# A change to a kernel

A Trainium2 kernel in raw Bass. Each change is traced through the code before it is run; then its result is given, and at the end why.

## The inputs

From the reference program:

~~~python
D_MODEL = 1024
BATCH = 1
SEQ = 256
DEPTH = 2
GRID_W = 64
CTX_LEN = 256
N_EVEN = (DEPTH + 1) // 2
N_ODD = DEPTH // 2
HEAD_DIM = 64
ATTN_HEADS = 8
KV_HEADS = 2
GQA_GROUP = ATTN_HEADS // KV_HEADS
WINDOW = 128
ATTN_BLOCK = 128
ROPE_BASE = 10000.0
GMLP_GROUPS = 8
GMLP_DIM = 64
CHUNK = 128
Q_W = ATTN_HEADS * HEAD_DIM
KV_W = KV_HEADS * HEAD_DIM
A_W = GMLP_GROUPS * GMLP_DIM
IN_W = Q_W + 2 * KV_W + 2 * A_W
MIX_W = Q_W + A_W
POOL_WINDOWS = (2, 4, 8, 16)
POOL_GROUPS = 4
POOL_DIM = D_MODEL // POOL_GROUPS
PEER_HEADS = 8
PEER_NKEYS = 128
PEER_EXPERTS = PEER_NKEYS * PEER_NKEYS
PEER_TOPK = 16
PEER_DKEY = 256
PEER_DHALF = PEER_DKEY // 2
PEER_BLOCK = 128
N_MOD = 6
EPS = 1e-6
DEPTH_2 = 1
NSA_HEADS = 8
NSA_KV_GROUPS = 2
NSA_HEADS_PER_GROUP = NSA_HEADS // NSA_KV_GROUPS
NSA_HEAD_DIM = 64
CMP_BLOCK = 32
CMP_STRIDE = 16
CMP_RATIO = CMP_BLOCK // CMP_STRIDE
CMP_HIDDEN = 256
SLC_BLOCK = 64
SLC_TOPK = 16
WINDOW_2 = 512
Q_BLOCK = 128
GLA_HEADS = 4
GLA_KEY_DIM = 64
def setup_inputs(seed=0):
    out = dict(first_inputs(seed))
    for name, value in second_inputs(seed + 1).items():
        if name != "x":
            out[name + "_2"] = value
    return out
def setup_inputs(seed=0):
    import zlib
    import numpy as np
    out = dict(_drawn_inputs(seed))
    spreads = {}
    factors = {'attn_sink': 8.0,
     'gmlp_b_s': 3.473,
     'pool_scale': 3.291,
     'cmp_pos_k_2': 64.0,
     'cmp_b1_k_2': 64.0,
     'cmp_b2_k_2': 64.0,
     'cmp_pos_v_2': 31.231,
     'cmp_b1_v_2': 28.04,
     'cmp_b2_v_2': 28.212,
     'gla_norm_g_2': 7.335,
     'b_grp_2': 28.96,
     'b_exp_2': 14.339,
     'g_final_2': 8.439,
     'cmp_w1_k_2': 3.696,
     'cmp_w2_k_2': 3.507,
     'g_ffn_2': 4.641}
    for name, (base, spread) in spreads.items():
        noise = np.random.default_rng([zlib.crc32(name.encode()), seed]).standard_normal(out[name].shape)
        drawn = base * np.exp(spread * noise) if base else spread * noise
        out[name] = __import__('jax').numpy.asarray(drawn.astype(out[name].dtype))
    for name, factor in factors.items():
        out[name] = (out[name] * factor).astype(out[name].dtype)
    return out
~~~

## The kernel

This version passes the check below. Parts that the changes do not touch are left out, as marked.

~~~python
from contextlib import ExitStack
import concourse.bass as bass
import numpy as np
from concourse import mybir
F32 = mybir.dt.float32
U32 = mybir.dt.uint32
I32 = mybir.dt.int32
ALU = mybir.AluOpType
ACT = mybir.ActivationFunctionType
AX = mybir.AxisListType.X
P = 128
T = 256
NT = T // P
D = 1024
KT = D // P
NEG = -1e30
EPS = 1e-6
SLOT = 4096
RING = 4
CAP = 64
PICKS = 128
GSLOTS = 8
HEAD = 16
BLOCKS = 16
# ... lines 25 to 37 left out
COL_AT, COL_W = offsets([
    ("c", 8), ("cctx", 8), ("b_a", 2), ("bs", 8), ("posk", 16), ("posv", 16), ("wsT", 1024), ("keysT", 512),
    ("w2k", 128), ("w2v", 128), ("wr", 288), ("wa2", 256)])
ROW_AT, ROW_W = offsets([
    ("sink", 8), ("glag", 512), ("brt", 36), ("b1k", 256), ("b1v", 256), ("b2k", 64), ("b2v", 64)])
# ... lines 43 to 49 stand in the diff
IN_BANK = (4, 5, 6, 4, 3, 3, 3, 3)
SCORE_BANK = [0, 1, 2, 3] + [k % 3 for k in range(12)]
ZC = [(512 * c, min(512, Z_W - 512 * c)) for c in range(10)]
DEALT = {"mod_w_0": CHUNKS_512, "mod_w_1": CHUNKS_512, "attn_in_w": INC, "attn_out_w": CHUNKS_512[0:2],
         "peer_w_q_0": CHUNKS_512[0:4], "peer_w_q_1": CHUNKS_512[0:4], "pool_w": [(0, 256)], "w_in_2": ZC,
# ... lines 55 to 71 stand in the diff
SHADOW = 4
STEPS = 15
# ... lines 74 to 81 left out
PER = 2
GROUPS = PICKS * NT // PER
# ... lines 84 to 87 left out
    return sum(OPERANDS[name] for name in names[:names.index(tag)]) + n
# ... lines 89 to 137 left out
def program(nc, a, out):
    ctx = ExitStack()
    with ctx:
# ... lines 141 to 146 left out
        S = Sems()
        const = sb("const", [P, CONST_W])
        cols = sb("cols", [P, COL_W])
        rows = sb("rows", [P, ROW_W])
# ... lines 151 to 154 left out
        hT = sb("hT", [P, KT, T])
        posi = sb("posi", [P, 3], I32)
        stat = sb("stat", [P, 64])
        ARENA = 20480
        arena = sb("arena", [P, ARENA])
        bank = [ctx.enter_context(nc.psum_tensor(f"bank{i}", [P, 512], F32)) for i in range(8)]
# ... lines 161 to 175 left out
        def cst(name):
            at, n = CONST_AT[name]
            return const[:, at:at + n]
# ... lines 179 to 181 left out
        def rw(name):
            at, n = ROW_AT[name]
            return rows[:, at:at + n]
        ident = cst("ident")
# ... lines 186 to 189 left out
        wr = col("wr").rearrange("p (k n) -> p k n", k=KT)
# ... lines 191 to 249 left out
        def dealt(name, c, k=KT):
            chunks = DEALT[name]
            at = k * sum(n for _, n in chunks[:c])
            return a[name][:, at:at + k * chunks[c][1]].rearrange("p (k n) -> p k n", k=k)
        loads, slots, freed, wat = [], [], [], {}
# ... lines 255 to 260 left out
        def stream(tag, aps, used, places=None):
            wat[tag] = len(loads)
            for c, ap in enumerate(aps):
                enter(ap, used(c), places and places[c])
# ... lines 265 to 288 left out
        stream("late0", [mod_row(8 + c) for c in (8, 9)], lambda i: ("modp", 12 + 8 + i + 1))
        regain(0, 0)
        stream("pool", [dealt("pool_w", 0)], lambda c: ("py_pool", 4))
        stream("wq1", [dealt("peer_w_q_1", c) for c in range(3)], query_used(1))
# ... lines 293 to 299 stand in the diff
        stream("w1v", [dealt("cmp_w1_v_2", 0, 16)], lambda c: ("hid", 1))
        stream("in2_fill", [dealt("w_in_2", c) for c in Z_ORDER[3:8]], lambda i: ("pin2", 2 * i + 8))
# ... lines 302 to 308 stand in the diff
            return wat["wq0_more"] + c - 1 if l == 0 and c else wat[f"wq{l}"] + c
        def row_load(r):
            return wat["rows"] + r if r < 15 else wat["row_last"]
# ... lines 312 to 316 left out
        def slot(i):
            _, k, n = loads[i].shape
            return ring[:, slots[i], 0:k * n].rearrange("p (k n) -> p k n", k=k)
        w_landed = [S[f"w_landed{i}"] for i in range(RING)]
        def wait_weight(eng, i):
            eng.wait_ge(w_landed[slots[i]], 16 * sum(loads[j] is not None and slots[j] == slots[i] for j in range(i + 1)))
# ... lines 323 to 327 left out
        def wait_gathered(eng, l, n):
            eng.wait_ge(S[f"gathered{n % GSLOTS}"], 16 * ((PICKS * NT * l + n) // GSLOTS + 1))
        g_landed = [S[f"g_landed{i}"] for i in range(2)]
        def wait_gain(eng, name):
            i = G_NAMES.index(name)
            eng.wait_ge(g_landed[i % 2], 16 * (i // 2 + 1))
            return gvec[:, i % 2, :]
        mo = Carve(0)
        w_moe = [ring[:, i, :] for i in range(RING)] + [mo(SLOT) for _ in range(2)]
        moe_landed = w_landed + [S[f"moe_landed{i}"] for i in range(RING, 6)]
# ... lines 338 to 341 left out
        cmb = mo(NT, 32)
        mst = mo(16, 36)
        pick = mo(NT, 2, 32)
        chosen = mo(NT, 32)
        place = mo(NT, 34)
        wts = mo(NT, 2)
# ... lines 348 to 356 left out
        PAIRS = 16
# ... lines 358 to 361 left out
        zy = h
# ... lines 363 to 369 left out
        X = Carve(b2.at + 1024)(2, 16, 64)
# ... lines 371 to 413 left out
        def _(sp):
# ... lines 415 to 458 left out
            sp.wait_ge(S["rows_made"], 2)
            sp.dma_start(const[:, band_at:CONST_W], a["const"][:, band_at:CONST_W]).then_inc(S["in_const"], 16)
            load_weights("wq0_last", 1)
            load_weights("late0", 2)
            sp.wait_ge(S["idx_ready"], 9)
# ... lines 464 to 466 left out
            sp.wait_ge(S["up_used"], GROUPS)
            load_weights("pool", 1)
            load_weights("wq1", 3)
            load_weights("wq1_last", 1)
            load_weights("late1", 2)
# ... lines 472 to 482 stand in the diff
            load_gain(7)
            load_weights("in2_last", 2)
# ... lines 485 to 499 stand in the diff
            sp.wait_ge(S["stored"], 16 * NT)
        @block.gpsimd
# ... lines 502 to 525 left out
        def _(act_):
            link = Chain(act_, S["act_chain"])
            def evac(tag, dsts, banks, before=0):
                for k, (dst, src) in enumerate(zip(dsts, banks)):
# ... lines 530 to 533 left out
                    act_.activation(dst, src, ACT.Copy).then_inc(S["operands_ev" if tag in OPERANDS else tag + "_ev"], 1)
            def norm(tag, src, junk):
                for t in range(NT):
                    act_.activation(junk[:, t], src[:, t], ACT.Square, accum_out=stat[:, t:t + 1]).then_inc(S["norm_sum"], 1)
                norm_root(tag)
            def norm_root(tag):
                act_.wait_ge(S["norm_mean"], rooted(tag, 0))
                act_.activation(stat[:, 4:6], stat[:, 2:4], ACT.Sqrt).then_inc(S["norm_root"], 1)
            def tile_sum(src, junk, t):
                act_.activation(junk[:, t], src[:, t], ACT.Square, accum_out=stat[:, t:t + 1]).then_inc(S["norm_sum"], 1)
            def tile_root(tag, t):
                act_.wait_ge(S["norm_mean"], rooted(tag, t))
# ... lines 546 to 556 stand in the diff
            act_.wait_ge(S["in_c"], 16)
            act_.activation(cols[:, 0:16], cols[:, 0:16], ACT.Silu).then_inc(S["silu_c"], 1)
            act_.wait_ge(S["in_ident"], 16)
            root_table()
            def first_out(i):
                act_.wait_ge(S["modp"], i + 1)
                act_.activation(mparts[:, i], bank[i % 2][:, :], ACT.Copy).then_inc(S["modp_ev"], 1)
                act_.wait_ge(S["mod"], i + 1)
                c = FIRST[i]
                act_.activation(flat(mod)[:, 512 * c:512 * c + 512], bank[2 + i % 2][:, :], ACT.Copy).then_inc(S["mod_ev"], 1)
            def context_out(i):
                act_.wait_ge(S["mod"], 4 + i + 1)
                c = FIRST[i]
                act_.activation(flat(modc)[:, 512 * c:512 * c + 512], bank[2 + i % 2][:, :], ACT.Copy).then_inc(S["mod_ev"], 1)
# ... lines 571 to 637 left out
            def peer(l):
# ... lines 639 to 684 left out
                def weigh(j):
                    t, at = PER * j // PICKS, PER * j % PICKS
                    part = act[:, t, at:at + PER]
# ... lines 688 to 694 left out
                    if j >= 2:
                        act_.wait_ge(S["up_used"], GROUPS * l + j - 1)
# ... lines 697 to 699 left out
                for j in range(GROUPS):
# ... lines 701 to 707 left out
                        gate_out(0)
                    if j == 10 or (j % HEAD == 8 and HEAD < j < 7 * HEAD):
# ... lines 710 to 720 stand in the diff
            tile_sum(x, h, 1)
            tile_root("n1_1", 1)
            for k in range(8):
                act_.wait_ge(S["operands"], operand("ppool", 2 * (k // 2) + 2))
                act_.activation(hT[:, k, :], bank[4 + k // 2][:, 256 * (k % 2):256 * (k % 2) + 256], ACT.Copy).then_inc(
# ... lines 726 to 735 stand in the diff
                    c0, width = ZC[c]
                    act_.wait_ge(S["pin2"], n + 1)
                    act_.activation(z[:, t, c0:c0 + width], bank[Z_BANK[n]][:, 0:width], ACT.Copy).then_inc(S["pin2_ev"], 1)
# ... lines 739 to 832 left out
            evac("tgo", [zT[:, :, P * t:P * t + P] for t in range(NT)],
                 [bank[t][:, :].rearrange("p (k t) -> p k t", k=4) for t in range(NT)])
# ... lines 835 to 847 stand in the diff
                def tokens(n):
                    for half in range(2):
                        act_.wait_ge(S["x_sel"], n + 1)
                        act_.activation(xs[:, 4 * half:4 * half + 4].rearrange("p a b -> p (a b)"), bank[half][:, :],
                                        ACT.Copy).then_inc(S["x_sel_ev"], 1)
                tokens(0)
                for i in range(PAIRS):
                    act_.wait_ge(S["moe_g"], 8 * (i + 1))
# ... lines 856 to 877 left out
                tile_root("nf2", t)
        @block.vector
        def _(v):
# ... lines 881 to 886 left out
            def norm(tag, src, dst, scale, shift=None):
                v.wait_ge(S["norm_sum"], normed(tag, NT))
                v.tensor_scalar(stat[:, 2:4], stat[:, 0:2], 1.0 / D, EPS, ALU.mult, ALU.add).then_inc(S["norm_mean"], 1)
                v.wait_ge(S["norm_root"], rooted(tag, 0))
                link(v.reciprocal(stat[:, 6:8], stat[:, 4:6]))
                for t in range(NT):
                    ins = v.scalar_tensor_tensor(out=dst[:, t], in0=src[:, t], scalar=stat[:, 6 + t:7 + t], in1=scale,
                                                 op0=ALU.mult, op1=ALU.mult)
                    if shift is not None:
                        link(ins)
                        ins = v.tensor_tensor(dst[:, t], dst[:, t], shift, ALU.add)
                    ins.then_inc(S["normed"], 1)
            def tile_mean(tag, t):
                v.wait_ge(S["norm_sum"], normed(tag, t + 1))
                v.tensor_scalar(stat[:, 2 + t:3 + t], stat[:, t:t + 1], 1.0 / D, EPS, ALU.mult, ALU.add).then_inc(S["norm_mean"], 1)
            def tile_norm(tag, t, src, dst, scale, shift):
                v.wait_ge(S["norm_root"], rooted(tag, t))
                link(v.reciprocal(stat[:, 6 + t:7 + t], stat[:, 4 + t:5 + t]))
# ... lines 905 to 910 stand in the diff
                    part = x[:, t, 512 * c:512 * c + 512]
                    link(v.tensor_tensor(gt[:, c], bank[banks[c]][:, :], gain[:, 512 * c:512 * c + 512], ALU.mult))
                    ins = v.tensor_tensor(part, part, gt[:, c], ALU.add)
# ... lines 914 to 933 left out
            def add_product(dst, products, gain, tag, done):
                for k in range(4):
                    c, t = k // 2, k % 2
                    v.wait_ge(S[tag], k + 1)
                    part = dst[:, t, 512 * c:512 * c + 512]
                    if gain is None:
                        ins = v.tensor_tensor(part, part, products[k][:, :], ALU.add)
                    else:
                        link(v.tensor_tensor(gt[:, k % 2], products[k][:, :], gain[:, 512 * c:512 * c + 512], ALU.mult))
                        ins = v.tensor_tensor(part, part, gt[:, k % 2], ALU.add)
                    if c == 1:
                        ins.then_inc(S[done], 1)
                    else:
                        link(ins)
# ... lines 948 to 957 left out
            v.tensor_scalar(stat[:, 2:4], stat[:, 0:2], 1.0 / D, EPS, ALU.mult, ALU.add).then_inc(S["norm_mean"], 1)
# ... lines 959 to 969 left out
                    v.tensor_tensor(part, part, by_half(mod[:, 0], half), ALU.add).then_inc(S["normed" if half else "x1_half"], 1)
# ... lines 971 to 992 left out
            v.tensor_scalar(stat[:, 2:4], stat[:, 0:2], 1.0 / D, EPS, ALU.mult, ALU.add).then_inc(S["norm_mean"], 1)
# ... lines 994 to 1003 left out
                v.tensor_tensor(ctxn[:, t], ctxn[:, t], modc[:, 0], ALU.add).then_inc(S["normed"], 1)
            v.wait_ge(S["normed"], normed("nctx", NT))
            v.tensor_copy(stat[:, 8:9], stat[:, 6:7]).then_inc(S["gain_used"], 1)
# ... lines 1007 to 1094 left out
            def peer(l):
# ... lines 1096 to 1133 left out
                        link(v.tensor_tensor(hot, bc(cst("iota")[:, 0:16], 1, 16 * heads), bc(abf[:, s, picks], 2, 16), ALU.is_equal))
# ... lines 1135 to 1150 left out
                def down(g):
                    t, hh = g // 8, g % 8
                    for k in range(HEAD):
                        row = gslot(l, HEAD * g + k)[:, 0:D]
                        wait_gathered(v, l, HEAD * g + k)
                        ins = v.scalar_tensor_tensor(out=row, in0=row, scalar=1.0, in1=h[:, t], op0=ALU.mult,
# ... lines 1157 to 1162 stand in the diff
                                gates(0, 0, 1)
                            for step in (2 * n, 2 * n + 1):
# ... lines 1165 to 1181 left out
                    v.tensor_tensor(x[:, t], x[:, t], flat(gx), ALU.add).then_inc(S["x_peer"], 1)
# ... lines 1183 to 1189 left out
                for g in range(BLOCKS):
# ... lines 1191 to 1197 left out
                        v.tensor_tensor(mrows2, mrows1, bank[7][:, :], ALU.add).then_inc(S["rows_made"], 1)
                    if g == 9:
# ... lines 1200 to 1205 stand in the diff
                        pool_scale = wait_gain(v, "pool")
                        v.tensor_tensor(mod[:, 2], mod[:, 2], pool_scale, ALU.mult).then_inc(S["gain_used"], 1)
                        v.wait_ge(S["gain_used"], 4)
                        tile_norm("n1_1", 0, x, h, mod[:, 1], mod[:, 0])
                if l == 0:
                    v.wait_ge(S["mod_ev"], 16 + 10)
                    gain_into(mod[:, 4], "norm2_1").then_inc(S["gain_used"], 1)
                    v.wait_ge(S["gain_used"], 5)
                else:
                    v.wait_ge(S["mod_ev"], 16 + 12)
                v.wait_ge(S["x_peer"], NT * l + 1)
                add_experts(1)
                v.wait_ge(S["x_peer"], NT * (l + 1))
            peer(0)
# ... lines 1220 to 1234 stand in the diff
            ang = tang[:, 0:3]
            for i in range(3):
                link(v.tensor_scalar(ang[:, i], cst("inv"), posf[:, i:i + 1], None, ALU.mult))
# ... lines 1238 to 1240 left out
            parts, rest = [], 2 * np.pi
# ... lines 1242 to 1252 left out
            def rope2(dst, src, tmp, n, row):
                np_ = src.shape[0]
                j = 2 if src.shape[1] > 64 else 1
                src = src.rearrange("p (j a f) -> p j a f", j=j, a=n)
                dst = dst.rearrange("p (a j f) -> p j a f", j=j, a=n)
# ... lines 1258 to 1463 left out
            link(v.reciprocal(gso, gso))
            link(v.tensor_tensor(go8, go8, bc(gso, 2, P), ALU.mult))
            link(v.tensor_tensor(zcat, zcat, bc(rw("glag"), 1, NT), ALU.mult))
# ... lines 1467 to 1481 stand in the diff
                with v.Fori(0, 16) as e:
                    for k in range(2):
                        for f in range(4):
                            v.wait_ge(S["sg_made"], e * 8 + (4 * k + f + 1))
                            v.wait_ge(S["moe_u"], e * 8 + (4 * k + f + 1))
                            v.tensor_tensor(hdn[:, f], sg[:, f % 2], bank[2 + f % 2][:, 0:T], ALU.mult).then_inc(S["hdn_made"], 1)
                        for i in range(4):
                            t, c = i // 2, i % 2
                            v.wait_ge(S["moe_y"], e * 8 + (4 * k + i + 1))
                            part = x[:, t, 512 * c:512 * c + 512]
# ... lines 1492 to 1539 stand in the diff
                link(v.tensor_scalar(pl, bank[6 + t][:, 0:32], 1000.0, None, ALU.add))
                link(v.scalar_tensor_tensor(out=pl, in0=chosen[:, t], scalar=-1000.0, in1=pl, op0=ALU.mult, op1=ALU.add))
            link(v.tensor_reduce(pmax, bank[3][:, 0:32], AX, ALU.max))
# ... lines 1543 to 1547 left out
                        ins = v.tensor_scalar(msel[:, t, CAP * k:CAP * k + CAP], cst("iota"), place[:, t, 2 * n + k:2 * n + k + 1],
                                              None, ALU.is_equal)
# ... lines 1550 to 1553 left out
                        ins = v.tensor_scalar(mselw[:, t, CAP * k:CAP * k + CAP], cst("iota"), place[:, t, 2 * n + k:2 * n + k + 1],
                                              cmb[:, t, 2 * n + k:2 * n + k + 1], ALU.is_equal, ALU.mult)
                ins.then_inc(S["weighed"], 1)
            crowded = v.value_load(crowd[0:1, 0:1], min_val=0, max_val=1)
            with v.If(crowded == 0):
# ... lines 1559 to 1575 left out
                for t in range(NT):
                    v.wait_ge(S["combined"], PAIRS + t)
                    for c in range(2):
                        part = x[:, t, 512 * c:512 * c + 512]
# ... lines 1580 to 1588 left out
                tile_mean("nf2", t)
# ... lines 1590 to 1594 left out
        def _(pe):
# ... lines 1596 to 1600 left out
            def accumulate(dst, pairs):
                for i, (lhsT, rhs) in enumerate(pairs):
                    ins = pe.matmul(dst, lhsT, rhs, start=i == 0, stop=i == len(pairs) - 1)
                return ins
            def tile(ap, t):
                return ap[:, P * t:P * t + P]
# ... lines 1607 to 1640 stand in the diff
                        ins = pe.matmul(dst[32 * j:32 * j + 32, :], column(2 * j + k), w[:, 2 * j + k],
                                        start=k == 0, stop=k == 1, skip_group_check=True)
# ... lines 1643 to 1838 left out
            def peer(l):
# ... lines 1840 to 1897 left out
                for j in range(GROUPS):
# ... lines 1899 to 1911 left out
                    ins.then_inc(S["up_used"], 1)
# ... lines 1913 to 1920 left out
                    if i == 7 and g in LATE[l]:
# ... lines 1922 to 1927 stand in the diff
            pool_bands(1)
            wait_weight(pe, wat["pool"])
            for t in range(NT):
                for c in range(2):
                    pe.wait_ge(S["operands_ev"], operand("ppool", 4 * c + 4))
                    for g in (2 * c, 2 * c + 1):
                        ins = accumulate(bank[2 * t + c][:, 256 * (g % 2):256 * (g % 2) + 256],
# ... lines 1935 to 1941 stand in the diff
                    i = z_load(c)
                    if t == 0:
                        wait_weight(pe, i)
                    earlier = [m for m in range(n) if Z_BANK[m] == Z_BANK[n]]
                    if earlier:
# ... lines 1947 to 1954 stand in the diff
                        pe.wait_ge(S["kcd"], t + 1)
                        ins = pe.transpose(tile(bank[kv], 2 * g + t), kcd[:, t, 2 * kv + g], ident)
# ... lines 1957 to 1959 left out
            for kv in range(2):
                wait_weight(pe, wat["w1k"] + kv)
# ... lines 1962 to 2071 left out
            def project4(weight, ready, k):
                i = wat[weight]
                if k == 0:
                    wait_weight(pe, i)
                    if ready == "tgo":
                        pe.wait_ge(S["operands_ev"], operand(ready, NT))
                    else:
                        pe.wait_ge(S[ready], NT)
                c, t = k // 2, k % 2
                accumulate(bank[4 + k][:, :], [(tile(zT[:, q], t), slot(i)[:, q, 512 * c:512 * c + 512]) for q in range(4)]
                           ).then_inc(S["branch"], 1)
# ... lines 2083 to 2104 left out
            for i, n in enumerate(HALVES):
# ... lines 2106 to 2111 left out
                for t in range(NT):
                    for q in range(2):
                        for g in range(2):
                            half = slice(64 * g, 64 * g + 64)
# ... lines 2116 to 2132 left out
            for t in range(NT):
                pe.wait_ge(S["AT"], 2 + 2 * len(HALVES))
                for q in range(2):
                    for c in (2 * t, 2 * t + 1):
                        if c:
                            pe.matmul(bank[t][:, 256 * q:256 * q + 256], QZ[:, q, c], st[:, c, q], start=c in (1, 2), stop=False,
                                      skip_group_check=True)
# ... lines 2140 to 2143 left out
            z_tiles(18, 19)
            pe.wait_ge(S["go_v"], 2)
            for t in range(NT):
# ... lines 2147 to 2162 stand in the diff
            pe.matmul(bank[6][:, 0:32], tri, chosen[:, 0], start=True, stop=True).then_inc(S["placed"], 1)
            accumulate(bank[7][:, 0:32], [(ones, chosen[:, 0]), (tri, chosen[:, 1])]).then_inc(S["placed"], 1)
            accumulate(bank[3][:, 0:32], [(ones, chosen[:, 0]), (ones, chosen[:, 1])]).then_inc(S["placed"], 1)
# ... lines 2166 to 2168 left out
            with pe.If(crowded == 0):
# ... lines 2170 to 2184 left out
                def combine(i):
                    pe.wait_ge(S["selT_made"], i + 1)
                    for t in range(NT):
                        for c in range(2):
                            pe.wait_ge(S["ysb_made"], 2 * i + c + 1)
                            ins = pe.matmul(bank[4 + 2 * t + c][:, :], selT[:, t], ysb[:, c], start=i == 0, stop=i == PAIRS - 1,
                                            skip_group_check=True)
# ... lines 2192 to 2262 left out
    part = {
        "c": lane(f["c"].reshape(D, 1)), "cctx": lane(f["c_ctx"].reshape(D, 1)), "b_a": lane(f["gla_b_a_2"].reshape(256, 1)),
        "bs": f["gmlp_b_s"][0].T, "posk": window_rows(f["cmp_pos_k_2"][0]), "posv": window_rows(f["cmp_pos_v_2"][0]),
        "wsT": f["gmlp_w_s"][0].transpose(2, 0, 1).reshape(P, -1),
        "keysT": f["peer_sub_keys"].transpose(3, 0, 1, 2).reshape(P, -1),
        "w2k": lane(f["cmp_w2_k_2"][0]), "w2v": lane(f["cmp_w2_v_2"][0]),
# ... lines 2269 to 2272 left out
    rows = np.concatenate([row[n] for n in ROW_AT])[None]
# ... lines 2274 to 2302 left out
~~~

## The check

Each version is built for the chip and then run in the instruction-level simulator with its race detector on. The run must end, and the outputs must be finite and agree with the reference within bounds. A version can fail by a data race, a semaphore race, a deadlock, NaN or inf, wrong values, a read of memory that it has not written, or a refusal by the build. The simulator fills memory that was never written with NaN and refuses most reads of bytes that still belong to an earlier tile.

## Change 1, to the kernel above

~~~diff
--- before.py
+++ after.py
@@ -43,7 +43,9 @@
 G_NAMES = ["norm1_0", "norm2_0", "norm1_1", "pool", "norm2_1", "final_1", "mix", "ffn", "final_2"]
 NORMS = ["n1_0", "nctx", "n2_0", "n1_1", "n2_1", "nf1", "nmix", "nffn", "nf2"]
 TURNS = ["t1_0", "tctx", "tcat", "t2_0", "t2_1", "tmix", "tzy", "tffn"]
-TILED = ("n2_0", "n1_1", "n2_1", "nf2")
+NORM_ORDER = [(name, t) for name in NORMS[:5] for t in range(NT)]
+NORM_ORDER += [(name, t) for t in range(NT) for name in ("nf1", "nmix")]
+NORM_ORDER += [(name, t) for name in ("nffn", "nf2") for t in range(NT)]
 CHUNKS_512 = [(512 * c, 512) for c in range(12)]
 INC = [(0, 512), (512, 512), (1024, 512), (1536, 256)]
 FIRST = (0, 2, 1, 3)
@@ -55,17 +57,17 @@
          "cmp_w1_k_2": [(0, 256)], "cmp_w1_v_2": [(0, 256)], "w_proj_nsa_2": [(0, D)], "w_proj_gla_2": [(0, D)],
          "w_out_2": CHUNKS_512[0:2]}
 Z_ORDER = (1, 0, 2, 3, 4, 5, 6, 7, 8, 9)
-Z_TILES = [(c, t) for c in Z_ORDER for t in range(NT)]
+Z_TILES = [(1, 0), (0, 0), (1, 1), (0, 1)] + [(c, t) for c in Z_ORDER[2:] for t in range(NT)]
 Z_BANK = (4, 5, 6, 7, 4, 5, 6, 7) + 8 * (6,) + (4, 5, 2, 3)
 def z_tiles_to(c):
-    return NT * (Z_ORDER.index(c) + 1)
+    return Z_TILES.index((c, NT - 1)) + 1
 def rooted(tag, t):
-    earlier = NORMS[:NORMS.index(tag)]
-    return sum(NT if name in TILED else 1 for name in earlier) + (t if tag in TILED else 0) + 1
+    together = NORMS[0:2]
+    return together.index(tag) + 1 if tag in together else NORM_ORDER.index((tag, t)) - 1
 def query_no(l, s):
     return 9 * l + s + 2
 def normed(tag, n):
-    return NT * NORMS.index(tag) + n
+    return NORM_ORDER.index((tag, n - 1)) + 1
 def turned(tag, n):
     return 4 * TURNS.index(tag) + n
 OPERANDS = {"tq1": 2, "pctx": 2, "tk1": 1, "ppool": 8, "tkc": 2, "th1": 1, "tq2": 4, "tgla": 3, "tkd": 2, "tgo": 2}
@@ -293,7 +295,7 @@
         lend(1)
         stream("wq1_last", [dealt("peer_w_q_1", 3)], lambda c: query_used(1)(3))
         stream("late1", [mod_row(8 + c) for c in (10, 11)], lambda i: ("modp", 12 + 10 + i + 1))
-        stream("in2", [dealt("w_in_2", c) for c in Z_ORDER[0:2]], lambda i: ("pin2", 2 * i + 2))
+        stream("in2", [dealt("w_in_2", c) for c in Z_ORDER[0:2]], lambda i: ("pin2", i + 3))
         regain(1, 0)
         stream("in2_third", [dealt("w_in_2", c) for c in Z_ORDER[2:3]], lambda i: ("pin2", 2 * i + 6))
         stream("w1k", [dealt("cmp_w1_k_2", 0, 16)], lambda c: ("hid", 1))
@@ -302,7 +304,7 @@
         stream("nsa", [dealt("w_proj_nsa_2", 0, 4)], lambda c: ("branch", 4))
         stream("in2_last", [dealt("w_in_2", c) for c in Z_ORDER[8:10]], lambda i: ("pin2", 2 * i + 18))
         stream("gla", [dealt("w_proj_gla_2", 0, 4)], lambda c: ("branch", 8))
-        stream("out2", [dealt("w_out_2", c) for c in range(2)], lambda c: ("pout2", 2 * c + 2))
+        stream("out2", [dealt("w_out_2", c) for c in range(2)], lambda c: ("pout2", c + 3), (2, 1))
         def query_load(l, c):
             if c == 3:
                 return wat[f"wq{l}_last"]
@@ -472,11 +474,11 @@
             sp.wait_ge(S["idx_ready"], 18)
             load_gain(5)
             load_gain(6)
-            sp.wait_ge(S["up_used"], 2 * GROUPS)
+            wait_gathered(sp, 1, PICKS * NT - 1)
             load_weights("in2", 2)
-            sp.dma_start(rows[:, 8:ROW_W], a["rows"][:, 8:ROW_W].to_broadcast([P, ROW_W - 8])).then_inc(S["in_rows"], 16)
             load_weights("in2_third", 1)
             load_weights("w1k", 1)
+            sp.dma_start(rows[:, 8:ROW_W], a["rows"][:, 8:ROW_W].to_broadcast([P, ROW_W - 8])).then_inc(S["in_rows"], 16)
             load_weights("w1v", 1)
             load_weights("in2_fill", 5)
             load_weights("nsa", 1)
@@ -485,15 +487,24 @@
             load_weights("gla", 1)
             load_weights("out2", 2)
             load_gain(8)
-            sp.wait_ge(S["x_mix"], NT * 3)
-            def load_pair(i):
-                for j, w in enumerate(("w_gate_2", "w_up_2", "w_down_2")):
+            def load_expert(i, j, k):
+                w = ("w_gate_2", "w_up_2", "w_down_2")[j]
+                sp.dma_start(w_moe[3 * k + j], a[w][2 * i + k]).then_inc(moe_landed[3 * k + j], 16)
+            sp.wait_ge(S["branch"], 4)
+            load_expert(0, 0, 1)
+            sp.wait_ge(S["branch"], 8)
+            load_expert(0, 0, 0)
+            sp.wait_ge(S["zy"], 4)
+            load_expert(0, 1, 1)
+            load_expert(0, 2, 1)
+            sp.wait_ge(S["pout2"], 4)
+            load_expert(0, 1, 0)
+            load_expert(0, 2, 0)
+            for i in range(1, PAIRS):
+                for j in range(3):
                     for k in range(2):
-                        if i:
-                            sp.wait_ge(S[("moe_g", "moe_u", "moe_y")[j]], 8 * i)
-                        sp.dma_start(w_moe[3 * k + j], a[w][2 * i + k]).then_inc(moe_landed[3 * k + j], 16)
-            for i in range(PAIRS):
-                load_pair(i)
+                        sp.wait_ge(S[("moe_g", "moe_u", "moe_y")[j]], 8 * i)
+                        load_expert(i, j, k)
             for t in range(NT):
                 sp.wait_ge(S["out_ready"], t + 1)
                 sp.dma_start(out[P * t:P * t + P, :], h[:, t]).then_inc(S["stored"], 16)
@@ -546,11 +557,15 @@
                 act_.activation(stat[:, 4 + t:5 + t], stat[:, 2 + t:3 + t], ACT.Sqrt).then_inc(S["norm_root"], 1)
             def root_table():
                 act_.activation(stat[:, 12:13], ones[:, 0:1], ACT.Sqrt)
+            def tile_turned_out(tag, t, dst=hT):
+                for half in range(2):
+                    g = 2 * t + half
+                    act_.wait_ge(S["turned"], turned(tag, g + 1))
+                    act_.activation(dst[:, 4 * half:4 * half + 4, P * t:P * t + P],
+                                    bank[g][:, :].rearrange("p (k t) -> p k t", k=4), ACT.Copy).then_inc(S["turned_ev"], 1)
             def transposes_out(tag, dst=hT):
-                for g in range(4):
-                    act_.wait_ge(S["turned"], turned(tag, g + 1))
-                    act_.activation(dst[:, 4 * (g % 2):4 * (g % 2) + 4, P * (g // 2):P * (g // 2) + P],
-                                    bank[g][:, :].rearrange("p (k t) -> p k t", k=4), ACT.Copy).then_inc(S["turned_ev"], 1)
+                for t in range(NT):
+                    tile_turned_out(tag, t, dst)
             def mod_total_out(n):
                 act_.wait_ge(S["mod"], 16 + n + 1)
                 act_.activation(flat(mod)[:, 512 * n:512 * n + 512], bank[6][:, :], ACT.Copy).then_inc(S["mod_ev"], 1)
@@ -710,11 +725,19 @@
                         gate_out(j // HEAD + 1)
                     if i == 5 and g in TOTALS[l]:
                         mod_total_out(TOTALS[l][g])
-                    if l == 0 and (g, i) == (11, 0):
-                        act_.wait_ge(S["x_peer"], 1)
+                    first = ("n1_1", "nf1")[l]
+                    if (g, i) == (11, 0):
+                        act_.wait_ge(S["x_peer"], NT * l + 1)
                         tile_sum(x, h, 0)
-                    if l == 0 and (g, i) == (13, 0):
-                        tile_root("n1_1", 0)
+                    if (g, i) == (13, 0):
+                        tile_root(first, 0)
+                    if l and (g, i) == (14, 2):
+                        act_.wait_ge(S["normed"], normed("nf1", 1))
+                        tile_sum(x, h, 0)
+                    if l and (g, i) == (15, 0):
+                        tile_root("nmix", 0)
+                    if l and (g, i) == (15, 7):
+                        tile_turned_out("tmix", 0)
                 root_table()
             peer(0)
             act_.wait_ge(S["x_peer"], NT)
@@ -726,10 +749,12 @@
                     S["operands_ev"], 1)
             peer(1)
             act_.wait_ge(S["x_peer"], 2 * NT)
-            norm("nf1", x, h)
-            act_.wait_ge(S["x_block1"], NT)
-            norm("nmix", x, h)
-            transposes_out("tmix")
+            tile_sum(x, h, 1)
+            tile_root("nf1", 1)
+            act_.wait_ge(S["normed"], normed("nf1", 2))
+            tile_sum(x, h, 1)
+            tile_root("nmix", 1)
+            tile_turned_out("tmix", 1)
             def z_out(*tiles):
                 for n in tiles:
                     c, t = Z_TILES[n]
@@ -835,13 +860,17 @@
             act_.wait_ge(S["pin2_ev"], z_tiles_to(9))
             for t in range(NT):
                 mix_gate(t, Z_MB, Z_W)
+            root_table()
             transposes_out("tzy")
-            act_.wait_ge(S["x_mix"], NT * 3)
-            norm("nffn", x, h)
-            transposes_out("tffn")
-            for t in range(NT):
+            for t in range(NT):
+                act_.wait_ge(S["x_mix"], NT * 2 + t + 1)
+                tile_sum(x, h, t)
+                tile_root("nffn", t)
+                tile_turned_out("tffn", t)
                 act_.wait_ge(S["r_sub"], t + 1)
                 act_.activation(mst[:, 6, 0:5], mst[:, 5, 0:5], ACT.Exp).then_inc(S["r_exp"], 1)
+                if t == 0:
+                    root_table()
             act_.wait_ge(S["crowd"], 1)
             crowded = act_.value_load(crowd[0:1, 0:1], min_val=0, max_val=1)
             with act_.If(crowded == 0):
@@ -905,6 +934,11 @@
                 link(v.scalar_tensor_tensor(out=dst[:, t], in0=src[:, t], scalar=stat[:, 6 + t:7 + t], in1=scale,
                                             op0=ALU.mult, op1=ALU.mult))
                 v.tensor_tensor(dst[:, t], dst[:, t], shift, ALU.add).then_inc(S["normed"], 1)
+            def tile_gained(tag, t, dst, scale):
+                v.wait_ge(S["norm_root"], rooted(tag, t))
+                link(v.reciprocal(stat[:, 6 + t:7 + t], stat[:, 4 + t:5 + t]))
+                v.scalar_tensor_tensor(out=dst[:, t], in0=x[:, t], scalar=stat[:, 6 + t:7 + t], in1=scale,
+                                       op0=ALU.mult, op1=ALU.mult).then_inc(S["normed"], 1)
             def add_tile(t, banks, gain, tag, done):
                 for c in range(2):
                     v.wait_ge(S[tag], 2 * t + c + 1)
@@ -1157,6 +1191,8 @@
                                                      op1=ALU.mult, accum_out=act[:, t, HEAD * hh + k:HEAD * hh + k + 1])
                         if k % PER == PER - 1:
                             ins.then_inc(S["down_used"], 1)
+                        if l and (g, k) == (BLOCKS - 1, 5):
+                            tile_gained("nmix", 0, h, wait_gain(v, "mix"))
                         n = HEAD * (g % 2) + k
                         if g < 2:
                             if n == 0:
@@ -1200,6 +1236,12 @@
                         add_experts(0)
                     if l == 0 and g == 12:
                         tile_mean("n1_1", 0)
+                    if l and g == 11:
+                        tile_mean("nf1", 0)
+                    if l and g == 13:
+                        tile_gained("nf1", 0, x, wait_gain(v, "final_1"))
+                    if l and g == 14:
+                        tile_mean("nmix", 0)
                     if l == 0 and g == 14:
                         v.wait_ge(S["mod_ev"], 16 + 6)
                         gain_into(mod[:, 1], "norm1_1").then_inc(S["gain_used"], 1)
@@ -1220,15 +1262,12 @@
             tile_mean("n1_1", 1)
             tile_norm("n1_1", 1, x, h, mod[:, 1], mod[:, 0])
             peer(1)
-            g = wait_gain(v, "final_1")
-            norm("nf1", x, x, g)
-            v.wait_ge(S["normed"], normed("nf1", NT))
-            v.tensor_copy(stat[:, 8:10], stat[:, 6:8]).then_inc(S["x_block1"], NT)
-            v.tensor_copy(stat[:, 10:11], stat[:, 6:7]).then_inc(S["gain_used"], 1)
-            g = wait_gain(v, "mix")
-            norm("nmix", x, h, g)
+            tile_mean("nf1", 1)
+            tile_gained("nf1", 1, x, wait_gain(v, "final_1"))
+            tile_mean("nmix", 1)
+            tile_gained("nmix", 1, h, wait_gain(v, "mix"))
             v.wait_ge(S["normed"], normed("nmix", NT))
-            v.tensor_copy(stat[:, 8:9], stat[:, 6:7]).then_inc(S["gain_used"], 1)
+            v.tensor_copy(stat[:, 8:9], stat[:, 6:7]).then_inc(S["gain_used"], 2)
             posf = stat[:, 12:15]
             v.wait_ge(S["in_pos"], 16)
             link(v.tensor_copy(posf, posi[:, :]))
@@ -1467,15 +1506,68 @@
             v.wait_ge(S["z_acts"], 4)
             v.tensor_tensor(zcat, zcat, z[:, :, Z_GR:Z_MA], ALU.mult).then_inc(S["go_v"], 1)
             v.wait_ge(S["z_acts"], 6)
-            for c in range(2):
-                for t in range(NT):
-                    v.wait_ge(S["branch"], 4 + 2 * c + t + 1)
+            for t in range(NT):
+                for c in range(2):
+                    v.wait_ge(S["branch"], 4 + 2 * t + c + 1)
                     mb = z[:, t, Z_MB + 512 * c:Z_MB + 512 * c + 512]
                     link(v.tensor_tensor(mb, bank[4 + 2 * c + t][:, :], mb, ALU.mult))
                     v.tensor_tensor(zy[:, t, 512 * c:512 * c + 512], zx[:, t, 512 * c:512 * c + 512], mb,
                                     ALU.add).then_inc(S["zy"], 1)
-            add_product(x, [bank[4 + k] for k in range(4)], None, "pout2", "x_mix")
-            v.wait_ge(S["x_mix"], NT * 3)
+            def add_out2(t, c):
+                v.wait_ge(S["pout2"], 2 * t + c + 1)
+                part = x[:, t, 512 * c:512 * c + 512]
+                return v.tensor_tensor(part, part, bank[4 + 2 * c + t][:, :], ALU.add)
+            def norm_ffn(t):
+                tile_mean("nffn", t)
+                tile_gained("nffn", t, h, wait_gain(v, "ffn"))
+            def router(t):
+                m = lambda r, n: mst[:, r, 0:n]
+                v.wait_ge(S["router"], t + 1)
+                link(v.tensor_tensor(m(0, 36), bank[4 + t][:, 0:36], rw("brt"), ALU.add))
+                link(v.tensor_copy(m(2, 4), m(0, 4)))
+                link(v.max(m(3, 8), m(2, 8)))
+                link(v.max_index(m(4, 8).bitcast(U32), m(3, 8), m(2, 8)))
+                link(v.tensor_copy(m(9, 8), m(4, 8).bitcast(U32)))
+                link(v.tensor_scalar(m(10, 4), cst("iota")[:, 0:4], m(9, 1), None, ALU.is_equal))
+                link(v.tensor_scalar(m(11, 8), mst[:, 0, 4:12], m(10, 1), None, ALU.mult))
+                for g in range(1, 4):
+                    link(v.scalar_tensor_tensor(out=m(11, 8), in0=mst[:, 0, 4 + 8 * g:12 + 8 * g], scalar=mst[:, 10, g:g + 1],
+                                                in1=m(11, 8), op0=ALU.mult, op1=ALU.add))
+                link(v.max(m(12, 8), m(11, 8)))
+                link(v.max_index(m(13, 8).bitcast(U32), m(12, 8), m(11, 8)))
+                link(v.tensor_copy(m(14, 8), m(13, 8).bitcast(U32)))
+                for n in range(2):
+                    link(v.tensor_scalar(m(1, 8), cst("iota")[:, 0:8], mst[:, 14, n:n + 1], None, ALU.is_equal))
+                    for g in range(4):
+                        ins = v.tensor_scalar(pick[:, t, n, 8 * g:8 * g + 8], m(1, 8), mst[:, 10, g:g + 1], None, ALU.mult)
+                    link(ins)
+                v.tensor_tensor(chosen[:, t], pick[:, t, 0], pick[:, t, 1], ALU.add).then_inc(S["chosen"], 1)
+                if t:
+                    v.wait_ge(S["r_exp"], t)
+                v.tensor_scalar(m(5, 4), m(0, 4), m(3, 1), None, ALU.subtract)
+                v.tensor_tensor(mst[:, 5, 4:5], mst[:, 12, 1:2], mst[:, 12, 0:1], ALU.subtract).then_inc(S["r_sub"], 1)
+                v.wait_ge(S["r_exp"], t + 1)
+                link(v.tensor_reduce(m(7, 1), m(6, 4), AX, ALU.add))
+                link(v.scalar_tensor_tensor(out=m(8, 1), in0=mst[:, 6, 4:5], scalar=1.0, in1=m(7, 1), op0=ALU.add,
+                                            op1=ALU.mult))
+                link(v.reciprocal(m(15, 1), m(8, 1)))
+                link(v.tensor_tensor(mst[:, 15, 1:2], m(15, 1), mst[:, 6, 4:5], ALU.mult))
+                link(v.tensor_copy(wts[:, t], mst[:, 15, 0:2]))
+                link(v.tensor_scalar(cmb[:, t], pick[:, t, 0], wts[:, t, 0:1], None, ALU.mult))
+                link(v.scalar_tensor_tensor(out=cmb[:, t], in0=pick[:, t, 1], scalar=wts[:, t, 1:2], in1=cmb[:, t],
+                                            op0=ALU.mult, op1=ALU.add))
+            link(add_out2(0, 0))
+            add_out2(0, 1).then_inc(S["x_mix"], 1)
+            norm_ffn(0)
+            link(v.memset(mst[:, 2, 0:8], NEG))
+            link(v.memset(place, 1000.0))
+            link(add_out2(1, 0))
+            router(0)
+            add_out2(1, 1).then_inc(S["x_mix"], 1)
+            norm_ffn(1)
+            v.wait_ge(S["normed"], normed("nffn", NT))
+            v.tensor_copy(stat[:, 8:9], stat[:, 6:7]).then_inc(S["gain_used"], 1)
+            router(1)
             def dense_moe():
                 v.tensor_copy(stat[:, 8:9], stat[:, 6:7]).then_inc(S["hdn_made"], 2)
                 v.tensor_copy(stat[:, 9:10], stat[:, 6:7]).then_inc(S["moe_added"], 4)
@@ -1492,48 +1584,6 @@
                             v.scalar_tensor_tensor(out=part, in0=bank[4 + i][:, :], scalar=cmb[:, t].rearrange("p (a b) -> p b a", b=2)[:, k, bass.ds(e, 1)], in1=part,
                                                    op0=ALU.mult, op1=ALU.add).then_inc(S["moe_added"], 1)
                 v.wait_ge(S["moe_added"], 4 + 128)
-            g = wait_gain(v, "ffn")
-            norm("nffn", x, h, g)
-            v.wait_ge(S["normed"], normed("nffn", NT))
-            v.tensor_copy(stat[:, 8:9], stat[:, 6:7]).then_inc(S["gain_used"], 1)
-            v.wait_ge(S["router"], NT)
-            for t in range(NT):
-                m = lambda r, n: mst[:, r, 0:n]
-                link(v.tensor_tensor(m(0, 36), bank[4 + t][:, 0:36], rw("brt"), ALU.add))
-                link(v.memset(m(2, 8), NEG))
-                link(v.tensor_copy(m(2, 4), m(0, 4)))
-                link(v.max(m(3, 8), m(2, 8)))
-                link(v.max_index(m(4, 8).bitcast(U32), m(3, 8), m(2, 8)))
-                link(v.tensor_copy(m(9, 8), m(4, 8).bitcast(U32)))
-                link(v.tensor_scalar(m(10, 4), cst("iota")[:, 0:4], m(9, 1), None, ALU.is_equal))
-                link(v.tensor_scalar(m(11, 8), mst[:, 0, 4:12], m(10, 1), None, ALU.mult))
-                for g in range(1, 4):
-                    link(v.scalar_tensor_tensor(out=m(11, 8), in0=mst[:, 0, 4 + 8 * g:12 + 8 * g], scalar=mst[:, 10, g:g + 1],
-                                                in1=m(11, 8), op0=ALU.mult, op1=ALU.add))
-                link(v.max(m(12, 8), m(11, 8)))
-                link(v.max_index(m(13, 8).bitcast(U32), m(12, 8), m(11, 8)))
-                link(v.tensor_copy(m(14, 8), m(13, 8).bitcast(U32)))
-                if t:
-                    v.wait_ge(S["r_exp"], t)
-                v.tensor_scalar(m(5, 4), m(0, 4), m(3, 1), None, ALU.subtract)
-                v.tensor_tensor(mst[:, 5, 4:5], mst[:, 12, 1:2], mst[:, 12, 0:1], ALU.subtract).then_inc(S["r_sub"], 1)
-                v.wait_ge(S["r_exp"], t + 1)
-                link(v.tensor_reduce(m(7, 1), m(6, 4), AX, ALU.add))
-                link(v.scalar_tensor_tensor(out=m(8, 1), in0=mst[:, 6, 4:5], scalar=1.0, in1=m(7, 1), op0=ALU.add,
-                                            op1=ALU.mult))
-                link(v.reciprocal(m(15, 1), m(8, 1)))
-                link(v.tensor_tensor(mst[:, 15, 1:2], m(15, 1), mst[:, 6, 4:5], ALU.mult))
-                link(v.tensor_copy(wts[:, t], mst[:, 15, 0:2]))
-                for n in range(2):
-                    link(v.tensor_scalar(m(1, 8), cst("iota")[:, 0:8], mst[:, 14, n:n + 1], None, ALU.is_equal))
-                    for g in range(4):
-                        ins = v.tensor_scalar(pick[:, t, n, 8 * g:8 * g + 8], m(1, 8), mst[:, 10, g:g + 1], None, ALU.mult)
-                    link(ins)
-                v.tensor_tensor(chosen[:, t], pick[:, t, 0], pick[:, t, 1], ALU.add).then_inc(S["chosen"], 1)
-                link(v.tensor_scalar(cmb[:, t], pick[:, t, 0], wts[:, t, 0:1], None, ALU.mult))
-                link(v.scalar_tensor_tensor(out=cmb[:, t], in0=pick[:, t, 1], scalar=wts[:, t, 1:2], in1=cmb[:, t],
-                                            op0=ALU.mult, op1=ALU.add))
-            link(v.memset(place, 1000.0))
             v.wait_ge(S["placed"], 3)
             for t in range(NT):
                 pl = place[:, t, 0:32]
@@ -1607,34 +1657,24 @@
             def keep_warm(n, b):
                 for _ in range(n):
                     pe.matmul(bank[b][:, :], ones, cst("causal"), start=True, stop=True)
+            def tile_transposes(src, t):
+                for half in range(2):
+                    for q in range(4):
+                        ins = pe.transpose(tile(bank[2 * t + half], q), tile(src[:, t], 4 * half + q), ident)
+                    ins.then_inc(S["turned"], 1)
             def transposes(tag, src, ready, per=1):
-                for g in range(4):
-                    t, half = g // 2, g % 2
+                for t in range(NT):
                     if ready in NORMS:
                         pe.wait_ge(S["normed"], normed(ready, t + 1))
                     else:
                         pe.wait_ge(S[ready], per * (t + 1))
-                    for q in range(4):
-                        k = 4 * half + q
-                        ins = pe.transpose(bank[g][:, P * q:P * q + P], src[:, t, P * k:P * k + P], ident)
-                    ins.then_inc(S["turned"], 1)
+                    tile_transposes(src, t)
             def project_out1(t, c):
                 pe.wait_ge(S["turned_ev"], turned("tcat", 2 * t + 2))
                 i = wat["out1"] + c
                 wait_weight(pe, i)
                 accumulate(bank[(4, 2)[t] + c][:, :], [(tile(hT[:, q], t), slot(i)[:, q]) for q in range(KT)]).then_inc(
                     S["pout1"], 1)
-            def project(tag, first, widths, ready):
-                pe.wait_ge(S["turned_ev"], turned(ready, 4))
-                for k in range(2 * len(widths)):
-                    c, t = k // 2, k % 2
-                    if k % 2 == 0:
-                        wait_weight(pe, first + c)
-                    if k >= 4:
-                        pe.wait_ge(S[tag + "_ev"], k - 3)
-                    w = slot(first + c)
-                    accumulate(bank[4 + k % 4][:, 0:widths[c]], [(tile(hT[:, i], t), w[:, i]) for i in range(KT)]).then_inc(
-                        S[tag], 1)
             def quartered(dst, column, w):
                 for k in range(2):
                     for j in range(4):
@@ -1922,6 +1962,9 @@
                         late_row(l, LATE[l][g])
                     if i == 3 and g in TOTALS[l]:
                         mod_total(TOTALS[l][g])
+                    if l and (g, i) == (BLOCKS - 1, 6):
+                        pe.wait_ge(S["normed"], normed("nmix", 1))
+                        tile_transposes(h, 0)
             peer(0)
             pe.wait_ge(S["x_peer"], 1)
             keep_warm(8, 0)
@@ -1935,7 +1978,6 @@
                                          [(tile(hT[:, 2 * g + i], t), slot(wat["pool"])[:, 2 * g + i]) for i in range(2)])
                     ins.then_inc(S["py_pool"], 1)
             peer(1)
-            transposes("tmix", h, "nmix")
             def z_tiles(*tiles):
                 for n in tiles:
                     c, t = Z_TILES[n]
@@ -1947,8 +1989,13 @@
                         pe.wait_ge(S["pin2_ev"], earlier[-1] + 1)
                     accumulate(bank[Z_BANK[n]][:, 0:ZC[c][1]], [(tile(hT[:, q], t), slot(i)[:, q]) for q in range(KT)]).then_inc(
                         S["pin2"], 1)
+            pe.wait_ge(S["turned_ev"], turned("tmix", 2))
+            pe.wait_ge(S["mod_ev"], 16 + 12)
+            z_tiles(0, 1)
+            pe.wait_ge(S["normed"], normed("nmix", 2))
+            tile_transposes(h, 1)
             pe.wait_ge(S["turned_ev"], turned("tmix", 4))
-            z_tiles(0, 1, 2, 3)
+            z_tiles(2, 3)
             for kv in range(2):
                 for g in range(2):
                     for t in range(NT):
@@ -2147,16 +2194,40 @@
                 for k in range(4):
                     ins = pe.transpose(tile(bank[t], k), tile(zcat[:, t], k), ident)
                 ins.then_inc(S["operands"], 1)
-            for k in range(4):
+            def turn_zy(t):
+                pe.wait_ge(S["zy"], 2 * t + 2)
+                tile_transposes(zy, t)
+            def out2(t, c, *parts):
+                pe.wait_ge(S["turned_ev"], turned("tzy", 2 * t + 2))
+                w = slot(wat["out2"] + c)
+                wait_weight(pe, wat["out2"] + c)
+                for q in parts:
+                    ins = pe.matmul(bank[4 + 2 * c + t][:, :], tile(hT[:, q], t), w[:, q], start=q == 0, stop=q == KT - 1,
+                                    skip_group_check=True)
+                if KT - 1 in parts:
+                    ins.then_inc(S["pout2"], 1)
+            def turn_ffn(t):
+                pe.wait_ge(S["normed"], normed("nffn", t + 1))
+                tile_transposes(h, t)
+            def route(t):
+                pe.wait_ge(S["turned_ev"], turned("tffn", 2 * t + 2))
+                accumulate(bank[4 + t][:, 0:36], [(tile(hT[:, i], t), wr[:, i]) for i in range(KT)]).then_inc(S["router"], 1)
+            for k in (0, 2, 1):
                 project4("gla", "tgo", k)
-            pe.wait_ge(S["zy"], 4)
-            transposes("tzy", zy, "zy")
-            project("pout2", wat["out2"], [512, 512], "tzy")
-            transposes("tffn", h, "nffn")
-            pe.wait_ge(S["turned_ev"], turned("tffn", 4))
-            for t in range(NT):
-                accumulate(bank[4 + t][:, 0:36], [(tile(hT[:, i], t), wr[:, i]) for i in range(KT)]).then_inc(S["router"], 1)
-            keep_warm(10, 2)
+            turn_zy(0)
+            project4("gla", "tgo", 3)
+            out2(0, 0, *range(KT))
+            turn_zy(1)
+            out2(0, 1, *range(KT))
+            out2(1, 0, *range(5))
+            turn_ffn(0)
+            out2(1, 0, *range(5, KT))
+            route(0)
+            out2(1, 1, *range(KT))
+            keep_warm(4, 0)
+            turn_ffn(1)
+            route(1)
+            keep_warm(6, 2)
             w_k = [w_moe[i].rearrange("p (k n) -> p k n", k=8 if i % 3 < 2 else 4) for i in range(6)]
             pe.wait_ge(S["chosen"], NT)
             tri = cst("tri")
~~~

### Trace

1. Hunks in order.
 - `NORM_ORDER` replaces `TILED`. `Z_TILES`, `z_tiles_to`, `rooted` and `normed` change.
 - Streams: `in2` is used at pin2 `i+3`; `out2` at pout2 `c+3`, with places `(2, 1)`.
 - SP: `up_used` gives way to `wait_gathered`, the `rows` load moves later, and pair 0's expert loads are split.
 - ACT: `tile_turned_out`; sums, roots and turns inside `peer(1)`; a tiled tail; per-tile `nffn`; two more `root_table()`.
 - DVE: `tile_gained`; hooks in blocks 11, 13, 14 and 15; `gain_used` +2; `zy` order; tiled `out2`, `nffn` and `router`.
 - PE: `tile_transposes`; `project` removed; tmix tile 0 at (15,6); split z tiles; gla order 0, 2, 1, 3; interleaved `out2`, `turn_ffn`, `route`; `keep_warm` on banks 0 and 2.

2. Norm counts. Positions 0..9 are the first five norms. Then nf1/0=10, nmix/0=11, nf1/1=12, nmix/1=13, nffn=14,15, nf2=16,17. `normed` is position+1. The first two norms take one root each, so `rooted("n2_0",0)`=4-1=3, as after two roots. nf1/0 gives 9, which the old formula also gave (2+2+2+2+1). The rest are nmix/0 10, nf1/1 11, nmix/1 12, nffn 13,14, nf2 15,16. ACT issues sums and roots in exactly this sequence, so the counts agree.

3. Does `peer(1)` deadlock? Rows are consumed in pairs: `g` is j//8 and `i` is j%8. The chain is:
 - ACT (11,0) waits x_peer 3, posted after `add_experts(0)` at DVE block 9.
 - DVE block 11 waits norm_sum 11; ACT (13,0) takes root 9.
 - DVE block 13 writes x tile 0 and posts normed 11.
 - ACT (14,2) waits 11 and sums; DVE block 14 waits norm_sum 12; ACT (15,0) takes root 10.
 - DVE, after k=5 of down(15), waits root 10, writes `h[:,0]` and posts 12.
 - PE (15,6) waits 12 and transposes; ACT (15,7) evacuates.
 Groups 0 to 2 of block 15 cover k=0..5, so ACT (15,0) needs only rows DVE has already issued. The chain advances if the block hooks follow `down(g)`. That line is left out. If the hooks came before `down(14)`, ACT (14,2) could need rows not yet produced. The down(15) hook fits hooks after `down`, but this is not proved.

4. Bytes in that overlap. ACT's junk goes to `h[:,0]`. `down(g)` reads `h[:,t]` with t=g//8, so blocks 8 to 15 read `h[:,1]` only, and x_peer 3 follows the tile 0 reads. The k=5 write goes to `h[:,0]` after root 10, which follows ACT's junk write. `x[:,0]` is rewritten in place after root 9, so after ACT's read; the second sum waits normed 11. The same-engine dependency, for which the Trainium skill's VectorE page says a wait is needed, passes through ACT's semaphore. The reciprocal is under `link`.

5. PSUM for the early tmix. Tile 0 uses banks 0 and 1 during block 15, tile 1 uses 2 and 3 after normed 14. The existing `pe.wait_ge(S["x_peer"], 1)` followed by `keep_warm(8, 0)` shows bank 0 belongs to tile 0's work and is free once it is added. Normed 12 follows that addition. Tiles 0 and 1 of z write banks 4 and 5 after `mod_ev` 28, which covers the late rows' totals. Whether gates or tile 1's products use banks 1, 4 or 5 is in lines left out, a residual risk of a bank race.

6. z tiles. Order (1,0),(0,0),(1,1),(0,1): `z_tiles_to(1)`=3, `z_tiles_to(0)`=4, later chunks as before. Weight waits fall on t=0, indices 0 and 1. Chunk 1's last use is pin2 3 and chunk 0's is 4, equal to `i+3`. Banks 4,5,6,7 are distinct. Tile 1's columns of hT are read only after turned_ev tmix 4. Closed.

7. SP loads. `wait_gathered(sp, 1, 255)` waits 16*(511//8+1)=1024 on gathered7, the full count of that slot's final gather, not an intermediate one. `in2` is placed ahead of `regain(1, 0)`, so it appears to use slots not lent to gathers. `in2_third` comes after it; whether `regain` carries the up_used condition is left out, but it stands in the slot bookkeeping. `rows[:, 8:]` now follows loads issued after the regain.

8. Gains. `final_1` has index 5, `mix` 6, so different `gvec` halves. The separate +1 increments become +2 after normed 14, raising the total from 5 to 7, after both gains' last reads. `ffn` then makes 8. No total is lost.

9. gla and zy. PE order k=0,2,1,3 is (c,t)=(0,0),(1,0),(0,1),(1,1). DVE waits `4 + 2*t + c + 1`, the same order, and reads bank 4+2c+t=4+k. zy 2 completes tile 0 and frees banks 4 and 6; zy 4 frees 5 and 7. `out2(0,0)` writes 4 after zy 2, and every later `out2` follows `turn_zy(1)`. Closed.

10. The interleaved tail. pout2: 1=(0,0), 2=(0,1), 3=(1,0), 4=(1,1), as `2*t+c+1` expects; chunk 0 ends at 3 and chunk 1 at 4. The split group in bank 5 has start at q=0 and stop at q=7; between them only banks 0 and 1 are written, so no zero region touches bank 5. `turn_ffn(0)` follows tzy turned_ev 2. Its hT target was last read by `out2(0,*)`, before those transposes. `route(0)` writes bank 4 after normed nffn 1, hence after `add_out2(0,0)`. `keep_warm(4, 0)` follows the evacuation of tffn 0. `route(1)` writes bank 5 after normed nffn 2. `keep_warm(6, 2)` follows tffn 4, and the placements follow chosen 2.

11. Can the tail hang? DVE router(0) needs route(0), issued before `out2(1,1)`, and r_exp 1 from ACT, whose waits are x_mix 5, root 13, turned and r_sub 1. All are issued earlier. Then x_mix 6 releases ACT's t=1. No cycle.

12. Scratch. `mst[:, 2, 0:8]` is set to NEG once; only 0:4 are rewritten, so 4:8 stay. `chosen` and `pick` are written before `cmb` reads `pick`. `mst[5]` for tile 1 waits r_exp 1. Writes to `place` and `mst` follow all zy work on DVE. Since `zy = h`, `h[:,0]` is overwritten only after x_mix 5, hence after its transposes. `root_table` writes stat 12, once `posf`; the first new call comes after tgo, which follows DVE's `go_v`, beyond the angle reads.

13. Early experts. `w_moe[3]` is loaded at branch 4, `w_moe[0]` at 8, `w_moe[4]` and `[5]` at zy 4, `[1]` and `[2]` at pout2 4. The last two match out2's places. The arena pair overwrites z data last read by DVE's mb step, covered by zy 4. Slots 3 and 0 are right if nsa sits in 3 and gla in 0. Is gla in 3 instead? The allocator lines are left out; only the expert order 3 then 0, with places 2 and 1, points to nsa=3. A race here cannot be shown.

14. Weighing. Every visible count, bank and buffer closes. The riskiest new access is the write of `h[:,0]` and banks 0, 1 inside block 15, closed by normed 12 and by down reading `h[:,1]` there. The remaining risks are hidden slot numbers, hidden peer banks (both a race) and hook placement (a hang). The forecast is a pass.

Verdict before the run: it passes the check (chance of passing: 77 in 100).

### Result

The version passed the check. It also gave the right result on a Trainium2 chip.

## Why change 1 passed

A near version failed with a data race:

~~~text
RaceCondition: Single-core race (core 0)
WRITE(stat) without proper synchronization with prior op READ(stat) which is Activation instruction #20, but this WRITE is only synchronized with Activation instructions through #19.
Prior Instruction I-2238 : ACT Activation wait:S[norm_mean]>=1 out=[dt.float32@stat_set+4:[[64, 128], [1, 2]]] in=[dt.float32@stat_set+2:[[64, 128], [1, 2]], 0, 1, 0] func=ActivationFunctionType.Sqrt  update:S[norm_root]++1
[cut]
~~~

From that version to this one:

~~~diff
--- before.py
+++ after.py
@@ -63,5 +63,6 @@
     return Z_TILES.index((c, NT - 1)) + 1
 def rooted(tag, t):
-    return NORM_ORDER.index((tag, t)) - 1
+    together = NORMS[0:2]
+    return together.index(tag) + 1 if tag in together else NORM_ORDER.index((tag, t)) - 1
 def query_no(l, s):
     return 9 * l + s + 2
~~~

The easiest break is the new root count. `NORM_ORDER` counts two tiles per norm, but `n1_0` and `nctx` each take both tiles in a single `Sqrt` over `stat[:, 2:4]`, after a single `norm_mean` increment. The line that keeps it right is `return together.index(tag) + 1 if tag in together else ...`. It gives 1 and 2. From `n2_0` on, `index - 1` gives 3 upward, because four tile entries stand for two roots.

The near version used `index - 1` everywhere, which gives -1 for `n1_0` and 1 for `nctx`. `norm_root` waits on that number. A wait for 1 is already met by the first norm's mean, so the `nctx` root can read `stat` +2 while the second mean is not yet written. The message names an ACT `Sqrt` with `wait:S[norm_mean]>=1` reading `stat` at +2. The unnamed write is likely the vector engine's second `v.tensor_scalar(stat[:, 2:4], ...)`. It follows the `nctx` sums, likely Activation #19, but not the root, #20.

The rule comes from the code and the message: where a wait alone has to order its engine after a producer, the value waited for must be at least the increments actually made up to the producer. Later norms are protected because both counts advance once per tile.

The trace in hindsight. The forecast was right. Step 2 decided it: it noted that the first two norms take one root each, which is the point the near version breaks. Its check that `rooted("n2_0",0)` is 3 holds in the near version too. Steps 3, 5, 7 and 13 rested on left-out lines or inference: hook placement after `down(g)`, the banks used inside `peer`, the effect of `regain(1, 0)`, and the ring slots of nsa and gla. The pass settles for the simulator that none of these gives a race or a hang, and the chip run gave the right result. The trace named no second fault.

To carry over. When a change replaces a semaphore count formula by an index into a per-tile list, recount the stages that still handle several tiles with one increment, starting from the first one.
